# A change to a kernel

A Trainium2 kernel in Tile for eight cores. Each change is traced through the code before it is run; then its result is given, and at the end why.

## The inputs

From the reference program:

~~~python
D_MODEL = 1024
BATCH = 1
SEQ = 512
DEPTH = 1
DA_HEADS = 8
DA_HEAD_DIM = 64
DA_V_DIM = 2 * DA_HEAD_DIM
DA_QK = DA_HEADS * 2 * DA_HEAD_DIM
DA_WIDTH = DA_HEADS * DA_V_DIM
DN_HEADS = 8
DN_KEY_DIM = 128
DN_VAL_DIM = 128
DN_QK = DN_HEADS * DN_KEY_DIM
DN_WIDTH = DN_HEADS * DN_VAL_DIM
DN_CONV = 4
DN_CHUNK = 64
MEM_LEN = 256
CA_HEADS = 4
CA_HEAD_DIM = 256
CA_WIDTH = CA_HEADS * CA_HEAD_DIM
N_BRANCH = 3
BRANCH_WIDTH = 1024
D_FF = 4 * D_MODEL
REL_BUCKETS = 32
REL_MAX_EXACT = 16
REL_MAX_DIST = 128
Q_BLOCK = 128
EPS = 1e-6
IN_SPLITS = (DA_QK, DA_QK, DA_WIDTH,
             DN_QK, DN_QK, DN_WIDTH, DN_WIDTH,
             DN_HEADS, DN_HEADS,
             CA_WIDTH,
             N_BRANCH * D_MODEL)
IN_WIDTH = sum(IN_SPLITS)
SPLIT_IDX = tuple(int(i) for i in np.cumsum(IN_SPLITS)[:-1])
kernel_name = "hybrid_diffattn_gdn_memxattn_gated_merge"
_drawn_inputs = setup_float32
def setup_float32(seed: int = 0) -> dict:
    key = jax.random.key(0)
    ks = jax.random.split(key, 24)
    nrm = jax.random.normal
    f32 = jnp.float32
    return {
        "x": nrm(ks[0], (BATCH, SEQ, D_MODEL), f32),
        "mem": nrm(ks[1], (BATCH, MEM_LEN, D_MODEL), f32),
        "rel_bias": 0.5 * nrm(ks[2], (REL_BUCKETS, DA_HEADS), f32),
        "w_in": nrm(ks[3], (DEPTH, D_MODEL, IN_WIDTH), f32) * D_MODEL ** -0.5,
        "conv_w": nrm(ks[4], (DEPTH, DN_CONV, 2 * DN_QK + DN_WIDTH), f32) * DN_CONV ** -0.5,
        "dn_a_log": jnp.log(jax.random.uniform(ks[5], (DEPTH, DN_HEADS), f32, 1.0, 16.0)),
        "dn_dt_bias": 0.1 * nrm(ks[6], (DEPTH, DN_HEADS), f32),
        "dn_norm_g": 1.0 + 0.1 * nrm(ks[7], (DEPTH, DN_VAL_DIM), f32),
        "da_lambda": 0.1 * nrm(ks[8], (DEPTH, 4, DA_HEAD_DIM), f32),
        "da_subln_g": 1.0 + 0.1 * nrm(ks[9], (DEPTH, DA_V_DIM), f32),
        "mem_norm_g": 1.0 + 0.1 * nrm(ks[10], (DEPTH, D_MODEL), f32),
        "w_mem_kv": nrm(ks[11], (DEPTH, D_MODEL, 2 * CA_WIDTH), f32) * D_MODEL ** -0.5,
        "w_branch": nrm(ks[12], (DEPTH, N_BRANCH, BRANCH_WIDTH, D_MODEL), f32) * BRANCH_WIDTH ** -0.5,
        "w_out": nrm(ks[13], (DEPTH, D_MODEL, D_MODEL), f32) * D_MODEL ** -0.5,
        "ln_mix_pre": 1.0 + 0.1 * nrm(ks[14], (DEPTH, D_MODEL), f32),
        "ln_mix_post": 1.0 + 0.1 * nrm(ks[15], (DEPTH, D_MODEL), f32),
        "ln_ff_pre": 1.0 + 0.1 * nrm(ks[16], (DEPTH, D_MODEL), f32),
        "ln_ff_post": 1.0 + 0.1 * nrm(ks[17], (DEPTH, D_MODEL), f32),
        "w_ff1": nrm(ks[18], (DEPTH, D_MODEL, D_FF), f32) * D_MODEL ** -0.5,
        "w_ff2": nrm(ks[19], (DEPTH, D_FF, D_MODEL), f32) * D_FF ** -0.5,
    }
def setup_float32(seed=0):
    import zlib
    import numpy as np
    out = dict(_drawn_inputs(seed))
    spreads = {}
    factors = {'dn_dt_bias': 36.675,
     'mem_norm_g': 4.746,
     'dn_a_log': 3.177,
     'dn_norm_g': 4.55,
     'da_subln_g': 2.768}
    for name, (base, spread) in spreads.items():
        noise = np.random.default_rng([zlib.crc32(name.encode()), seed]).standard_normal(out[name].shape)
        drawn = base * np.exp(spread * noise) if base else spread * noise
        out[name] = __import__('jax').numpy.asarray(drawn.astype(out[name].dtype))
    for name, factor in factors.items():
        out[name] = (out[name] * factor).astype(out[name].dtype)
    return out
def setup_inputs():
    return {k: jnp.asarray(v).astype(jnp.bfloat16) for k, v in setup_float32(0).items()}
~~~

## The kernel

This version passes the check below. Parts that the changes do not touch are left out, as marked.

~~~python
import math
from contextlib import ExitStack
import numpy as np
import ml_dtypes
import concourse.bass as bass
from concourse import mybir
F32 = mybir.dt.float32
BF = mybir.dt.bfloat16
AF = mybir.ActivationFunctionType
OP = mybir.AluOpType
AX = mybir.AxisListType
ALL8 = ("core_a", "core_b", "hbm")
GROUP = [list(range(8))]
EPS = 1e-6
START_WARM = 40
WARM = 86
WARM_Y = 14
NEG = -1e30
SYNC = mybir.DependencyInfo(mybir.DependencyClass.Sync, mybir.DependencyReason.DATA)
LEVELS = (1, 2, 4, 8, 16, 32, 64)
def input_shard_spec():
    return {
        "rel_bias": (None, ALL8),
        "dn_a_log": (None, ALL8),
        "dn_dt_bias": (None, ALL8),
        "w_ff1": (None, None, ALL8),
    }
def _bucket_of(dist):
    d = np.maximum(dist, 1).astype(np.float32)
    large = 16 + (np.log(d / np.float32(16)) / np.float32(np.log(8.0)) * np.float32(16)).astype(np.int32)
    large = np.minimum(large, 31)
    return np.where(dist < 16, dist, large)
def _consts():
    bf = ml_dtypes.bfloat16
    ident = np.eye(128, dtype=np.float32)
    i = np.arange(128)
    r, c = i[:, None], i[None, :]
    anti = ident[::-1]
    mask_a = np.where(r <= c, 0.0, NEG)
    mask_l = np.where(c < r, 0.0, -NEG)
    lv = []
    for s in LEVELS:
        lv.append(((r // (2 * s) == c // (2 * s)) & ((r // s) % 2 == 1) & ((c // s) % 2 == 0)).astype(np.float32))
    pack = np.concatenate([anti, mask_a, mask_l] + lv, axis=1).astype(bf)
    t = np.arange(640)
    dist = 511 - t
    oh = np.zeros((33, 640), np.float32)
    b = _bucket_of(np.maximum(dist, 0))
    for k in range(640):
        if dist[k] >= 0:
            oh[b[k], k] += 8.0
            oh[31, k] -= 8.0
        else:
            oh[32, k] = NEG
    upper = (r <= c).astype(np.float32)
    return ident.astype(bf), pack, oh.astype(bf), upper
def kernel(tc, ins, outs):
    nc = tc.nc
    V, S, G, PE, SP = nc.vector, nc.scalar, nc.gpsimd, nc.tensor, nc.sync
    ident_np, pack_np, oh_np, upper_np = _consts()
    ident_d = nc.inline_tensor(ident_np, name="c_ident")
    pack_d = nc.inline_tensor(pack_np, name="c_pack")
    oh_d = nc.inline_tensor(oh_np, name="c_oh")
    upper_d = nc.inline_tensor(upper_np, name="c_upper")
    pid = nc.sync.partition_id()
    pidv = nc.vector.partition_id()
    with ExitStack() as ctx:
        wp = ctx.enter_context(tc.tile_pool(name="wp", bufs=1))
        tp = ctx.enter_context(tc.tile_pool(name="tp", bufs=2))
        PSUM = bass.MemoryType.PSUM
        ps = ctx.enter_context(tc.tile_pool(name="ps", bufs=1, space=PSUM))
        p1 = ExitStack()
        sb = p1.enter_context(tc.tile_pool(name="sb", bufs=1))
        def W(shape, name, dt=BF, tag=None):
            return wp.tile(shape, dt, name=name, tag=tag or name)
        def B(shape, name, dt=BF):
            return sb.tile(shape, dt, name=name, tag=name)
        cnt = [0]
        def T(shape, name, dt=F32, bufs=2):
            cnt[0] += 1
            return tp.tile(shape, dt, name=f"{name}_{cnt[0]}", tag=name, bufs=bufs)
        NB = {"pd": 3, "pa": 2, "pw": 1, "pc": 1, "pg": 1}
        def P(shape, dt=F32, tag="pd"):
            cnt[0] += 1
            return ps.tile(shape, dt, name=f"{tag}_{cnt[0]}", tag=tag, bufs=NB[tag])
        ident = W([128, 128], "ident")
        S.dma_start(out=ident[:], in_=ident_d[:, :])
        rows_a = W([8, 128], "rows_a")
        S.dma_start(out=rows_a[:, :], in_=ins["ln_mix_pre"][0].rearrange("(k p) -> k p", p=128))
        x_sb = [W([128, 1024], f"x{t}", tag=f"s{t}") for t in range(4)]
        for t in range(4):
            SP.dma_start(out=x_sb[t][:], in_=ins["x"][0, t * 128:(t + 1) * 128, :])
        rows = W([46, 128], "rows")
        w_in = ins["w_in"][0].rearrange("(k p) n -> p k n", p=128)
        def load_cols(name, off, tag, n=128, mult=128):
            t = W([128, 8, n], name, tag=tag)
            SP.dma_start(out=t[:], in_=w_in[:, :, bass.ds(pid * mult + off, n)])
            return t
        w_k = load_cols("w_k", 4096, "s4")
        wba = W([128, 8, 16], "wba")
        SP.dma_start(out=wba[:], in_=w_in[:, :, 7168:7184])
        wtm = W([128, 8, 130], "wtm", tag="q0")
        SP.dma_start(out=wtm[:, :, 0:128], in_=w_in[:, :, bass.ds(pid * 128 + 2048, 128)])
        SP.dma_start(out=rows[18:30, :],
                     in_=ins["conv_w"][0].rearrange("j (s c) -> (j s) c", s=3)[:, bass.ds(pid * 128, 128)])
        w_q = load_cols("w_q", 3072, "s5")
        w_v = load_cols("w_v", 5120, "s6")
        w_z = load_cols("w_z", 6144, "s11")
        oh = W([33, 640], "oh")
        G.dma_start(out=oh[:], in_=oh_d[:, :])
        rel33 = W([33, 1], "rel33")
        V.memset(rel33[32:33, :], 1.0)
        G.dma_start(out=rel33[0:32, :], in_=ins["rel_bias"][:, :])
        G.dma_start(out=rows[0:8, :], in_=ins["mem_norm_g"][0].rearrange("(k p) -> k p", p=128))
        G.dma_start(out=rows[8:16, :], in_=ins["ln_ff_pre"][0].rearrange("(k p) -> k p", p=128))
        G.dma_start(out=rows[16:17, :], in_=ins["da_subln_g"][:, :])
        G.dma_start(out=rows[17:18, :], in_=ins["dn_norm_g"][:, :])
        G.dma_start(out=rows[30:38, :], in_=ins["ln_mix_post"][0].rearrange("(k p) -> k p", p=128))
        G.dma_start(out=rows[38:46, :], in_=ins["ln_ff_post"][0].rearrange("(k p) -> k p", p=128))
        alog = B([128, 1], "alog")
        G.dma_start(out=alog[:], in_=ins["dn_a_log"][0].partition_broadcast(128))
        dtb = B([128, 1], "dtb")
        G.dma_start(out=dtb[:], in_=ins["dn_dt_bias"][0].partition_broadcast(128))
        upper = B([128, 128], "upper", F32)
        G.dma_start(out=upper[:], in_=upper_d[:, :])
        pack = W([128, 10 * 128], "pack")
        G.dma_start(out=pack[:], in_=pack_d[:, :])
        lamv = W([128, 256], "lamv")
        G.dma_start(out=lamv[:], in_=ins["da_lambda"][0].flatten().partition_broadcast(128))
        w_daq = load_cols("w_daq", 0, "s7")
        w_dak = load_cols("w_dak", 1024, "s8")
        mem_sb = [W([128, 1024], f"mem{t}", tag=f"s{9 + t}") for t in range(2)]
        for t in range(2):
            SP.dma_start(out=mem_sb[t][:], in_=ins["mem"][0, t * 128:(t + 1) * 128, :])
        wm = ins["w_mem_kv"][0].rearrange("(k p) n -> p k n", p=128)
        half_pid = pid // 2
        w_mk = W([128, 8, 256], "w_mk", tag="q1")
        SP.dma_start(out=w_mk[:], in_=wm[:, :, bass.ds(half_pid * 256, 256)])
        w_cq = W([128, 8, 256], "w_cq", tag="q2")
        SP.dma_start(out=w_cq[:], in_=w_in[:, :, bass.ds(half_pid * 256 + 7184, 256)])
        w_mv = W([128, 8, 128], "w_mv", tag="s0")
        SP.dma_start(out=w_mv[:], in_=wm[:, :, bass.ds(pid * 128 + 1024, 128)])
        w_g = [load_cols(f"w_g{i}", 8208 + i * 1024, f"s{1 + i}") for i in range(3)]
        xr = W([64, 1024], "xr", tag="xr")
        SP.dma_start(out=xr[:], in_=ins["x"][0, bass.ds(pid * 64, 64), :])
        wbr = ins["w_branch"][0].rearrange("i (k p) n -> i p k n", p=128)
        w_br = [None, None, None]
        ts = [W([128, 2, 1024], f"w_bra{k}", tag=f"b{k}") for k in range(4)]
        for k in range(4):
            SP.dma_start(out=ts[k][:], in_=wbr[0, :, 2 * k:2 * k + 2, :])
        w_br[0] = [ts[k // 2][:, k % 2, :] for k in range(8)]
        ts = [W([128, 4, 1024], f"w_brc{k}", tag=f"c{k}") for k in range(2)]
        for k in range(4):
            SP.dma_start(out=ts[k // 2][:, 2 * (k % 2):2 * (k % 2) + 2, :], in_=wbr[2, :, 2 * k:2 * k + 2, :])
        w_br[2] = [ts[k // 4][:, k % 4, :] for k in range(8)]
        w_br[1] = []
        for k in range(8):
            t = W([128, 1024], f"w_brb{k}", tag=f"s{4 + k}")
            SP.dma_start(out=t[:], in_=wbr[1, :, k, :])
            w_br[1].append(t[:])
        w_out = W([128, 8, 1024], "w_out")
        w_ov = ins["w_out"][0].rearrange("(k p) n -> p k n", p=128)
        for k in range(0, 8, 2):
            SP.dma_start(out=w_out[:, k:k + 2, :], in_=w_ov[:, k:k + 2, :])
        anti = pack[:, 0:128]
        mask_a = pack[:, 128:256]
        mask_l = pack[:, 256:384]
        lvm = [pack[:, 384 + 128 * i:512 + 128 * i] for i in range(len(LEVELS))]
        S.preload_act_table_set("natural_log_exp_and_others")
        wi = [None]
        def warm(after, n):
            with tc.issue_after(after.ins):
                for _ in range(n):
                    wi[0] = PE.matmul(warm_ps[0][:, 0:128], lhsT=onesb[:], rhs=onesb[:], start=True, stop=True)
        mhalf = W([128, 8], "mhalf", F32)
        V.memset(mhalf[:], -0.5)
        epsb = W([128, 3], "epsb", F32)
        V.memset(epsb[:, 2:3], math.log(EPS))
        V.memset(epsb[:, 0:1], EPS)
        V.memset(epsb[:, 1:2], 4 * EPS)
        ones32 = B([128, 128], "ones32", F32)
        V.memset(ones32[:], 1.0)
        onesb = W([128, 128], "onesb")
        V.memset(onesb[:], 1.0)
        warm_ps = [P([128, 512], tag="pc")]
        for _ in range(START_WARM):
            PE.matmul(warm_ps[0][:, 0:128], lhsT=onesb[:], rhs=onesb[:], start=True, stop=True)
        def rsqrt(out, in_, scale, eps, n, tag="rsq_d"):
            t = T([128, 8], tag)
            V.tensor_scalar(out=t[:, 0:n], in0=in_, scalar1=float(scale), scalar2=float(eps), op0=OP.mult, op1=OP.add)
            return G.tensor_tensor(out=out, in0=t[:, 0:n], in1=mhalf[:, 0:n], op=OP.pow)
        def rsqrt_sum(out, in_, eps):
            n = in_.shape[-1]
            t = T([128, 8], "rsq_s")
            V.tensor_scalar(out=t[:, 0:n], in0=in_, scalar1=eps, scalar2=None, op0=OP.add)
            return G.tensor_tensor(out=out, in0=t[:, 0:n], in1=mhalf[:, 0:n], op=OP.pow)
        def rsqrt_act(out, in_, scale, bias):
            S.activation(out=out, in_=in_, func=AF.Ln, scale=float(scale), bias=bias)
            return S.activation(out=out, in_=out, func=AF.Exp, scale=-0.5)
        pca_ps = P([128, 8], BF, tag="pa")
        PE.transpose(pca_ps[:, :], rows_a[:, :], ident[0:8, 0:8])
        pca = W([128, 8], "pca", F32)
        V.tensor_copy(out=pca[:], in_=pca_ps[:, :])
        ssx = W([128, 4], "ssx", F32)
        rx = W([128, 4], "rx", F32)
        xn = x_sb
        xT = [W([128, 512], f"xT{k}") for k in range(8)]
# ... lines 208 to 222 left out
        S.activation(out=urow[:, 0:512], in_=pr[0:1, :], func=AF.Copy)
        pr = P([128, 128], tag="pa")
        PE.matmul(pr[0:1, :], lhsT=rel33[:], rhs=oh[:, 512:640], start=True, stop=True)
        S.activation(out=urow[:, 512:640], in_=pr[0:1, :], func=AF.Copy)
        R = W([128, 512], "R")
# ... lines 228 to 236 left out
        def proj(w, lo=0, tag="pg", inst=False):
            p = P([128, 512], tag=tag)
            for k in range(8):
                i = PE.matmul(p[:], lhsT=w[:, k, lo:lo + 128], rhs=xT[k][:], start=k == 0, stop=k == 7)
            return (p, i) if inst else p
# ... lines 242 to 247 left out
        V.tensor_copy(out=pcb[:], in_=pcb_ps[:, 0:46])
        V.tensor_copy(out=wtm[:, :, 128:129], in_=wba[:, :, bass.ds(pidv, 1)])
        V.tensor_copy(out=wtm[:, :, 129:130], in_=wba[:, :, bass.ds(pidv + 8, 1)])
# ... lines 251 to 261 left out
        S.activation(out=xc[0][:, 3:515], in_=p[:], func=AF.Copy)
# ... lines 263 to 271 left out
        V.tensor_scalar(out=ba[:, 1, :], in0=ba[:, 1, :], scalar1=dtb[:, 0:1], scalar2=None, op0=OP.add)
        absba = B([128, 8], "absba", F32)
        baf = ba[:].rearrange("p a b -> p (a b)")
        V.scalar_tensor_tensor(out=absba[:], in0=baf, scalar=-1.0, in1=baf, op0=OP.mult, op1=OP.max)
        ealog = B([128, 1], "ealog", F32)
        S.activation(out=ealog[:], in_=alog[:], func=AF.Exp)
        eba = B([128, 8], "eba", F32)
        S.activation(out=eba[:], in_=absba[:], func=AF.Exp, scale=-1.0)
# ... lines 280 to 284 left out
        V.scalar_tensor_tensor(out=lnb[:], in0=ba[:, 0, :], scalar=0.0, in1=lnba[:, 0:4], op0=OP.min, op1=OP.subtract)
        g = B([128, 4], "g", F32)
        V.scalar_tensor_tensor(out=g[:], in0=ba[:, 1, :], scalar=0.0, in1=lnba[:, 4:8], op0=OP.max, op1=OP.add)
        V.tensor_scalar(out=g[:], in0=g[:], scalar1=ealog[:, 0:1], scalar2=-1.0, op0=OP.mult, op1=OP.mult)
# ... lines 289 to 295 left out
        V.tensor_copy(out=gcl[:], in_=gp[:, 0:8])
        gcol, glast = gcl[:, 0:4], gcl[:, 4:8]
        sc_in = B([128, 16], "sc_in", F32)
        V.tensor_copy(out=sc_in[:, 0:8], in_=gcl[:])
        V.tensor_tensor(out=sc_in[:, 8:12], in0=glast, in1=gcol, op=OP.subtract)
        V.tensor_tensor(out=sc_in[:, 12:16], in0=gcol, in1=lnb[:], op=OP.add)
        sce = B([128, 20], "sce", F32)
        S.activation(out=sce[:, 0:16], in_=sc_in[:], func=AF.Exp)
        S.activation(out=sce[:, 16:20], in_=lnb[:], func=AF.Exp)
        e_g, e_last, e_tail, e_bg, beta = (sce[:, 4 * i:4 * i + 4] for i in range(5))
        ngcol = B([128, 4], "ngcol", F32)
        V.tensor_scalar(out=ngcol[:], in0=gcol, scalar1=-1.0, scalar2=None, op0=OP.mult)
# ... lines 308 to 314 left out
        V.tensor_tensor(out=gl[:], in0=gr[:], in1=mask_l.unsqueeze(1).to_broadcast([128, 4, 128]), op=OP.add)
        V.tensor_tensor(out=ga[:], in0=gr[:], in1=mask_a.unsqueeze(1).to_broadcast([128, 4, 128]), op=OP.add)
        e1, e3 = ga, gl
        def bc(a):
            return a.unsqueeze(2).to_broadcast([128, 4, 128])
        hi = []
        def conv(s):
            p = P([128, 4, 128])
            for t in range(4):
                for j in range(4):
                    PE.matmul(p[:, t, :], lhsT=xc[s][:, t * 128 + j:t * 128 + j + 128], rhs=dg[s][:, j, :],
                              start=j == 0, stop=j == 3)
            th = T([128, 4, 128], "th")
            S.activation(out=th[:], in_=p[:], func=AF.Tanh, scale=0.5)
            h = B([128, 4, 128], f"h{s}")
            hi.append(V.scalar_tensor_tensor(out=h[:], in0=th[:], scalar=1.0, in1=p[:], op0=OP.add, op1=OP.mult))
            return h
# ... lines 332 to 346 left out
        def hat(h, i):
            ht = B([128, 4, 128], f"hat{i}")
            V.tensor_tensor(out=ht[:], in0=h[:], in1=bc(rqk[:, i, :]), op=OP.mult)
            return ht
        def tr4(src, name, eng):
            p = P([128, 4, 128], BF)
            for c in range(4):
                PE.transpose(p[:, c, :], src[:, c, :], ident[:])
            o = B([128, 4, 128], name)
            if eng == 0:
                V.tensor_copy(out=o[:], in_=p[:])
            else:
                S.activation(out=o[:], in_=p[:], func=AF.Copy)
            return o
# ... lines 361 to 366 left out
        S.activation(out=xc[2][:, 3:515], in_=p[:], func=AF.Copy)
        hq = conv(1)
        p = proj(w_z, tag="pg")
        S.activation(out=zf[:], in_=p[:], func=AF.Copy)
# ... lines 371 to 383 left out
        V.scalar_tensor_tensor(out=negL[:], in0=p[:], scalar=-1.0, in1=e3[:], op0=OP.mult, op1=OP.mult)
        xi = []
        XX = [B([128, 2, 2, 128], f"XX{h}") for h in range(2)]
        def x_init():
            idb = ident[:].unsqueeze(1).to_broadcast([128, 2, 128])
            for hh in range(2):
                p = P([128, 2, 128])
                for c in range(2):
                    PE.matmul(p[:, c, :], lhsT=nls[0][:, hh * 2 + c, :], rhs=ident[:], start=True, stop=True)
                V.tensor_tensor(out=XX[hh][:, 0], in0=p[:], in1=idb, op=OP.add)
                xi.append(V.tensor_tensor(out=XX[hh][:, 1], in0=nls[0][:, hh * 2:hh * 2 + 2, :], in1=idb, op=OP.add))
# ... lines 395 to 403 left out
        def part(ap, s, odd):
            return ap.rearrange("p c (b two s) -> p (c b) two s", two=2, s=s)[:, :, odd, :]
# ... lines 406 to 433 left out
        V.tensor_scalar(out=nbg[:], in0=e_bg, scalar1=-1.0, scalar2=None, op0=OP.mult)
        hb = B([128, 4], "hb", F32)
        V.tensor_scalar(out=hb[:], in0=beta, scalar1=0.5, scalar2=None, op0=OP.mult)
# ... lines 437 to 455 left out
        V.tensor_tensor(out=aT[:], in0=p[:], in1=e1[:], op=OP.mult)
# ... lines 457 to 466 left out
        def gate(i, tag):
            p = proj(w_g[i], tag=tag)
            last_act.append(S.activation(out=gth[i][:], in_=p[:], func=AF.Tanh, scale=0.5))
# ... lines 470 to 482 left out
        V.tensor_copy(out=sbf[0][:], in_=sp0[:])
        V.tensor_copy(out=sf[:], in_=sp0[:])
# ... lines 485 to 488 left out
        S.activation(out=amT[:], in_=am[:], func=AF.Copy)
# ... lines 490 to 500 left out
        V.tensor_tensor(out=qeT[:], in0=qe[:], in1=qdT[:, 1:4, :], op=OP.add)
        ybT = W([128, 512], "ybT")
        gdn = W([128, 1], "gdn", F32)
        V.tensor_scalar(out=gdn[:], in0=pcb[:, 17:18], scalar1=0.5, scalar2=None, op0=OP.mult)
# ... lines 505 to 509 left out
        S.activation(out=ybT[:], in_=po[:].rearrange("p a b -> p (a b)"), func=AF.Copy)
        gate(0, "pd")
        p1.close()
        late = ctx.enter_context(tc.tile_pool(name="late", bufs=1, reuse_waits="tile"))
        late_tiles = [late.tile([128, 2, 1024], BF, name=f"w2e{i}", tag=f"w2e{i}") for i in range(8)]
        grv = [W([128, 8, 64], f"grv{i}") for i in range(3)]
        yrv = [W([128, 8, 64], f"yrv{i}") for i in range(3)]
        def exchange(pairs, stream=None):
            with tc.collective(replica_groups=GROUP, shared_outs=[dst[:] for _, dst in pairs], sems=len(pairs),
                               stream=stream) as cc:
                for i, (src, dst) in enumerate(pairs):
                    cc.remote_dma_broadcast_einops(dst[:], src[:].rearrange("p (s f) -> p s f", s=8),
                                                   remote_sem=cc.sems[i], rearrange="R p S f -> S p R f")
                for i, (src, dst) in enumerate(pairs):
                    cc.wait_inc(cc.sems[i], 16, acquire=[dst[:]])
        szr = W([128, 8, 64], "szr", tag="hr3")
        def squares(i):
            sq = T([128, 8, 64], "sq", BF)
            return sq, V.tensor_tensor(out=sq[:], in0=yrv[i][:], in1=yrv[i][:], op=OP.mult)
        def head_norm(i, sq, gain, tag, gated=None):
            ss = P([128, 8, 64], tag=tag)
            PE.matmul(ss[:].rearrange("p a b -> p (a b)"), lhsT=onesb[:], rhs=sq[:].rearrange("p a b -> p (a b)"),
                      start=True, stop=True)
            rt = T([128, 8, 64], "th")
            rsqrt_act(rt[:], ss[:], 1.0 / 128, epsb[:, 0:1])
            V.scalar_tensor_tensor(out=yrv[i][:] if gated is None else rt[:], in0=yrv[i][:], scalar=gain[:, 0:1], in1=rt[:],
                                   op0=OP.mult, op1=OP.mult)
            if gated is not None:
                V.tensor_tensor(out=yrv[i][:], in0=rt[:], in1=gated[:], op=OP.mult)
# ... lines 539 to 543 left out
        V.tensor_tensor(out=lam_t[:].rearrange("p (a b) -> p a b", a=2),
                        in0=lamv[:].rearrange("p (a c b) -> p a c b", a=2, c=2)[:, :, 0, :],
                        in1=lamv[:].rearrange("p (a c b) -> p a c b", a=2, c=2)[:, :, 1, :], op=OP.mult)
        V.tensor_reduce(out=lam_s[:], in_=lam_t[:].rearrange("p (a b) -> p a b", a=2), axis=AX.X, op=OP.add)
        lam_e = W([128, 2], "lam_e", F32)
        S.activation(out=lam_e[:], in_=lam_s[:], func=AF.Exp)
        lam_neg = W([128, 1], "lam_neg", F32)
        V.scalar_tensor_tensor(out=lam_neg[:], in0=lam_e[:, 1:2], scalar=-0.2, in1=lam_e[:, 0:1], op0=OP.add,
                               op1=OP.subtract)
# ... lines 553 to 556 left out
        S.activation(out=qz[0:64, 0, :], in_=p[0:64, :], func=AF.Copy)
        S.activation(out=qz[64:128, 1, :], in_=p[64:128, :], func=AF.Copy)
        kda = W([128, 512], "kda")
        p = proj(w_dak, tag="pa")
        S.activation(out=kda[:], in_=p[:], func=AF.Copy)
        yaT = W([128, 512], "yaT")
        gsub = W([128, 1], "gsub", F32)
        V.tensor_scalar(out=gsub[:], in0=pcb[:, 16:17], scalar1=0.8, scalar2=None, op0=OP.mult)
# ... lines 565 to 620 left out
        S.activation(out=mkT[:], in_=p[:], func=AF.Copy)
# ... lines 622 to 626 left out
        S.activation(out=mv[:], in_=p[:], func=AF.Copy)
        cqT = [W([128, 512], f"cqT{j}") for j in range(2)]
        for j in range(2):
            p = proj(w_cq, j * 128)
            S.activation(out=cqT[j][:], in_=p[:], func=AF.Copy)
        da_block(3)
        pn = W([128, 4, 256], "pn")
        def ca_scores(tt):
            p = P([128, 2, 256], tag="pc" if tt == 0 else "pd")
            for j in range(2):
                t = tt * 2 + j
                for kd in range(2):
                    PE.matmul(p[:, j, :], lhsT=cqT[kd][:, t * 128:(t + 1) * 128], rhs=mkT[:, kd, :], start=kd == 0,
                              stop=kd == 1)
            mx = T([128, 2], "mxc")
            V.tensor_reduce(out=mx[:], in_=p[:], axis=AX.X, op=OP.max)
            V.tensor_scalar(out=mx[:], in0=mx[:], scalar1=-0.0625, scalar2=None, op0=OP.mult)
            sm = T([128, 2], "smc")
            pc = T([128, 2, 256], "pc", BF, bufs=1)
            for j in range(2):
                S.activation(out=pc[:, j, :], in_=p[:, j, :], func=AF.Exp, scale=0.0625, bias=mx[:, j:j + 1],
                             accum_out=sm[:, j:j + 1])
            V.reciprocal(out=sm[:], in_=sm[:])
            for j in range(2):
                last = V.tensor_scalar(out=pn[:, tt * 2 + j, :], in0=pc[:, j, :], scalar1=sm[:, j:j + 1], scalar2=None,
                                       op0=OP.mult)
            return last
        ca_scores(0)
        da_block(2)
        pni = ca_scores(1)
        da_block(1)
        with tc.issue_after(pni.ins):
            sqb = squares(1)
        da_block(0)
        pt = P([128, 2, 512], BF, tag="pc")
        for mb in range(2):
            for t in range(4):
                PE.transpose(pt[:, mb, t * 128:(t + 1) * 128], pn[:, t, mb * 128:(mb + 1) * 128], ident[:])
        pcT = W([128, 2, 512], "pcT")
        V.tensor_copy(out=pcT[:, 0], in_=pt[:, 0])
        S.activation(out=pcT[:, 1], in_=pt[:, 1], func=AF.Copy)
        p = P([128, 512], tag="pc")
        for mb in range(2):
            PE.matmul(p[:], lhsT=mv[:, mb, :], rhs=pcT[:, mb, :], start=mb == 0, stop=mb == 1)
        ycT = W([128, 512], "ycT")
        yci = S.activation(out=ycT[:], in_=p[:], func=AF.Copy)
        gate(1, "pg")
        gate(2, "pg")
        with ExitStack() as after:
            for one in last_act:
                after.enter_context(tc.issue_after(one.ins))
            S.preload_act_table_set("natural_log_exp_and_others")
        w1 = [W([128, 512], f"w1_{k}", tag=f"xT{k}") for k in range(8)]
        w2 = [late_tiles[0:4], late_tiles[4:8], [W([128, 2, 1024], f"w2b{k}", tag=f"b{k}") for k in range(4)],
              [W([128, 2, 1024], f"w2q{k}", tag=f"q{k}") for k in range(4)]]
        w2v = ins["w_ff2"][0].rearrange("(r m p) n -> m p r n", p=128, m=4)
        w1v = ins["w_ff1"][0].rearrange("(k p) n -> k p n", p=128)
        paced = []
        def load_w2(i, after=None, js=range(4)):
            for j in js:
                d = SP.dma_start(out=w2[i][j][:], in_=w2v[i, :, 2 * j:2 * j + 2, :])
                first = paced[-2] if len(paced) > 1 else None
                for one in (first, after):
                    if one is not None:
                        tc.add_manual_dep(d.ins, one.ins.name, SYNC, reason="pace of the weight loads")
                paced.append(d)
        load_w2(0, js=(0, 1, 2))
        acc = [None]
        bp = [None] * 3
        def branch(i, halves=1):
            n = 8 // halves
            bp[i] = [P([128, n, 64], tag="pd") for _ in range(halves)]
            for oc in range(8):
                for k in range(8):
                    mi = PE.matmul(bp[i][oc // n][:, oc % n, :], lhsT=w_br[i][k][:, oc * 128:(oc + 1) * 128],
                                   rhs=yrv[i][:, k, :], start=k == 0, stop=k == 7)
                    if i == 2 and oc == 0 and k == 0:
                        load_w2(0, mi, (3,))
                        for kk in range(8):
                            d = SP.dma_start(out=w1[kk][:], in_=w1v[kk])
                            tc.add_manual_dep(d.ins, mi.ins.name, SYNC, reason="weights after the exchange")
                        load_w2(1, mi)
            return mi
        def mixin(i, outs=None):
            t = W([128, 8, 64], f"mixt{i}", F32, tag=("pn", "qz", "pcT")[i])
            n = 8 // len(bp[i])
            for h, p in enumerate(bp[i]):
                sl = slice(n * h, n * h + n)
                V.scalar_tensor_tensor(out=t[:, sl], in0=grv[i][:, sl], scalar=1.0, in1=p[:], op0=OP.add, op1=OP.mult)
                if outs is not None:
                    V.tensor_tensor(out=outs[h][:], in0=acc[0][:, sl], in1=t[:, sl], op=OP.add)
                elif acc[0] is not None:
                    V.tensor_tensor(out=acc[0][:, sl], in0=acc[0][:, sl], in1=t[:, sl], op=OP.add)
            acc[0] = acc[0] or t
        exchange([(gth[0], grv[0]), (gth[1], grv[1]), (ycT, yrv[2]), (gth[2], grv[2]), (yaT, yrv[0])], "y")
        warm_ps[0] = P([128, 512], tag="pa")
        warm(pv[-1], WARM_Y)
        with tc.issue_after(wi[0].ins):
            head_norm(1, sqb[0], gdn, "pg", szr)
        b2 = branch(2)
        mixin(2)
        head_norm(0, squares(0)[0], gsub, "pa")
        branch(1)
        mixin(1)
        branch(0, 2)
        mix = [W([128, 4, 64], f"mix{h}", tag=f"gth{h}") for h in range(2)]
        mixin(0, mix)
        with tc.issue_after(b2.ins):
            xresT = W([128, 8, 64], "xresT")
            xg2 = W([128, 8, 64], "xg2", F32, tag="pack")
            g12 = W([128, 8], "g12", F32)
            G.tensor_tensor(out=g12[:], in0=pcb[:, 30:38], in1=pcb[:, 8:16], op=OP.mult)
            pt = P([128, 8, 64], BF, tag="pg")
            for k in range(8):
                PE.transpose(pt[:, k, :], xr[:, k * 128:(k + 1) * 128], ident[0:64, 0:64])
            S.activation(out=xresT[:], in_=pt[:], func=AF.Copy)
            G.tensor_tensor(out=xg2[:], in0=xresT[:], in1=pcb[:, 8:16].unsqueeze(2).to_broadcast([128, 8, 64]), op=OP.mult)
        def bk(a):
            return a.unsqueeze(1).to_broadcast([128, 8, 64])
        def gk(lo):
            return pcb[:, lo:lo + 8].unsqueeze(2).to_broadcast([128, 8, 64])
        def tok_ssq(src):
            sq = T([128, 8, 64], "sq", BF)
            pp_ = P([128, 64], tag="pw")
            for h in range(2):
                in_ = src[h][:] if isinstance(src, list) else src[:, 4 * h:4 * h + 4]
                S.activation(out=sq[:, 4 * h:4 * h + 4], in_=in_, func=AF.Square)
                for k in range(4 * h, 4 * h + 4):
                    i = PE.matmul(pp_[:], lhsT=onesb[:], rhs=sq[:, k, :], start=k == 0, stop=k == 7)
            return pp_, i
        po = [P([128, 4, 64], tag=t) for t in ("pc", "pg")]
        for kh in range(2):
            for oc in range(8):
                for k in range(4):
                    PE.matmul(po[oc // 4][:, oc % 4, :], lhsT=w_out[:, 4 * kh + k, oc * 128:(oc + 1) * 128],
                              rhs=mix[kh][:, k, :], start=kh == 0 and oc % 4 == 0 and k == 0,
                              stop=kh == 1 and oc % 4 == 3 and k == 3)
        pp_, si = tok_ssq(po)
        r1 = T([128, 64], "rr")
        rsqrt_act(r1[:], pp_[:], 1.0 / 1024, epsb[:, 1:2])
        og = T([128, 8, 64], "th")
        for h in range(2):
            sl = slice(4 * h, 4 * h + 4)
            V.tensor_tensor(out=og[:, sl], in0=po[h][:], in1=g12[:, sl].unsqueeze(2).to_broadcast([128, 4, 64]), op=OP.mult)
        n2 = [W([128, 2, 64], f"n2_{q}") for q in range(4)]
        for q in range(4):
            sl = slice(2 * q, 2 * q + 2)
            with tc.issue_after(n2i.ins) if q else ExitStack():
                V.tensor_tensor(out=og[:, sl], in0=og[:, sl], in1=r1[:].unsqueeze(1).to_broadcast([128, 2, 64]), op=OP.mult)
            n2i = V.tensor_tensor(out=n2[q][:], in0=og[:, sl], in1=xg2[:, sl], op=OP.add)
        n2r = [W([128, 8, 128], f"n2r{q}", tag=f"s{q}") for q in range(4)]
        hid = [W([128, 512], f"hid{m}", tag=("kda", "mkT", "R", "vda")[m]) for m in range(4)]
        hidr = [W([128, 8, 64], f"hidr{m}", tag=("cqT0", "cqT1", "hr2", "hr3")[m]) for m in range(4)]
        with tc.collective(replica_groups=GROUP, shared_outs=[t[:] for t in n2r], sems=4) as cc:
            for q in range(4):
                cc.remote_dma_broadcast_einops(n2r[q][:], n2[q][:].rearrange("p k t -> p (k t)"), remote_sem=cc.sems[q],
                                               repeat="R p f -> S p R f")
            for q in range(4):
                cc.wait_inc(cc.sems[q], 16, acquire=[n2r[q][:]])
        warm_ps[0] = P([128, 512], tag="pa")
        warm(si, WARM)
        pm = [P([128, 512], tag="pd" if m < 3 else "pg") for m in range(4)]
        for ks in ((0, 1), (2, 3), (4, 5, 6, 7)):
            for m in range(4):
                for k in ks:
                    mi = PE.matmul(pm[m][:], lhsT=w1[k][:, m * 128:(m + 1) * 128],
                                   rhs=n2r[k // 2][:, :, k % 2 * 64:(k % 2 + 1) * 64], start=k == 0, stop=k == 7)
                    if m == 0 and k == 0:
                        load_w2(2, mi)
                        load_w2(3, mi)
        for m in range(4):
            rl = T([128, 512], "rl", BF)
            S.activation(out=rl[:], in_=pm[m][:], func=AF.Relu)
            V.tensor_tensor(out=hid[m][:], in0=rl[:], in1=rl[:], op=OP.mult)
        hg = W([128, 8, 64], "hg", F32, tag="pcT")
        with tc.issue_after(n2i.ins):
            for h in range(2):
                sl = slice(4 * h, 4 * h + 4)
                V.tensor_tensor(out=hg[:, sl], in0=po[h][:], in1=gk(30)[:, sl], op=OP.mult)
        hres = W([128, 8, 64], "hres", BF, tag="qz")
        V.tensor_tensor(out=hg[:], in0=hg[:], in1=bk(r1[:]), op=OP.mult)
        V.tensor_tensor(out=hres[:], in0=hg[:], in1=xresT[:], op=OP.add)
        def tok_ssq_col(src):
            sq = T([128, 8, 64], "sq", BF)
            pp_ = P([64, 8], tag="pw")
            for h in range(2):
                in_ = src[h][:] if isinstance(src, list) else src[:, 4 * h:4 * h + 4]
                S.activation(out=sq[:, 4 * h:4 * h + 4], in_=in_, func=AF.Square)
                for k in range(4 * h, 4 * h + 4):
                    PE.matmul(pp_[:, 0:1], lhsT=sq[:, k, :], rhs=onesb[:, 0:1], start=k == 0, stop=k == 7)
            return pp_
        def to_tokens(src):
            pt = P([64, 4, 128], BF)
            for oc in range(4):
                PE.transpose(pt[:, oc, :], src[:, oc, :], ident[:])
            return pt[:].rearrange("p a b -> p (a b)")
        pp_ = tok_ssq_col(hres)
        e2 = W([64, 1], "e2", F32)
        S.activation(out=e2[:], in_=pp_[:, 0:1], func=AF.Ln, scale=1.0 / 1024, bias=epsb[0:64, 0:1])
        S.activation(out=e2[:], in_=e2[:], func=AF.Exp, scale=2.0, bias=epsb[0:64, 2:3])
        hrt = [W([64, 512], f"hrt{h}", tag=f"b{h}_") for h in range(2)]
        with tc.collective(replica_groups=GROUP, shared_outs=[h[:] for h in hidr], sems=4) as cc:
            for m in range(4):
                cc.remote_dma_broadcast_einops(hidr[m][:], hid[m][:].rearrange("p (s f) -> p s f", s=8),
                                               remote_sem=cc.sems[m], rearrange="R p S f -> S p R f")
            for m in range(4):
                cc.wait_inc(cc.sems[m], 16, acquire=[hidr[m][:]])
        pf = [P([128, 4, 64], tag="pa") for _ in range(2)]
        for m, halves in ((0, (range(8),)), (1, (range(8),)), (2, (range(8),)), (3, (range(4), range(4, 8)))):
            for ocs in halves:
                for k in range(8):
                    for oc in ocs:
                        PE.matmul(pf[oc // 4][:, oc % 4, :], lhsT=w2[m][k // 2][:, k % 2, oc * 128:(oc + 1) * 128],
                                  rhs=hidr[m][:, k, :], start=m == 0 and k == 0 and oc % 4 == 0,
                                  stop=m == 3 and k == 7 and oc % 4 == 3)
        for h in range(2):
            V.tensor_copy(out=hrt[h][:], in_=to_tokens(hres[:, 4 * h:4 * h + 4]))
        pp_ = tok_ssq_col(pf)
        r3 = T([64, 1], "r3")
        V.scalar_tensor_tensor(out=r3[:], in0=pp_[:, 0:1], scalar=1.0 / 1024, in1=e2[:], op0=OP.mult, op1=OP.add)
        S.activation(out=r3[:], in_=r3[:], func=AF.Ln)
        S.activation(out=r3[:], in_=r3[:], func=AF.Exp, scale=-0.5)
        fin = [W([64, 512], f"fin{h}", tag=("yaT", "ycT")[h]) for h in range(2)]
        finr = [W([64, 8, 512], f"finr{h}", tag=f"c{h}") for h in range(2)]
        pts = []
        for h in range(2):
            fg = T([128, 4, 64], "ft", BF)
            V.tensor_tensor(out=fg[:], in0=pf[h][:], in1=gk(38)[:, 4 * h:4 * h + 4], op=OP.mult)
            pts.append(to_tokens(fg))
        for h in range(2):
            V.scalar_tensor_tensor(out=fin[h][:], in0=pts[h], scalar=r3[:, 0:1], in1=hrt[h][:], op0=OP.mult, op1=OP.add)
        with tc.collective(replica_groups=GROUP, shared_outs=[t[:] for t in finr], sems=2) as cc:
            for h in range(2):
                cc.remote_dma_broadcast_einops(finr[h][:], fin[h][:], remote_sem=cc.sems[h], repeat="R p f -> S p R f")
            for h in range(2):
                cc.wait_inc(cc.sems[h], 16, acquire=[finr[h][:]])
        ov = outs[0][0].rearrange("(r t) (h f) -> h t r f", t=64, h=2)
        SP.dma_start(out=ov[0], in_=finr[0][:])
        S.dma_start(out=ov[1], in_=finr[1][:])
~~~

## The check

Each version is built for the chip and then run in the instruction-level simulator with its race detector on. The run must end, and the outputs must be finite and agree with the reference within bounds. A version can fail by a data race, a semaphore race, a deadlock, NaN or inf, wrong values, a read of memory that it has not written, or a refusal by the build. The simulator fills memory that was never written with NaN and refuses most reads of bytes that still belong to an earlier tile. Tile gives a tile its slot at its first write; tiles of one tag take their slots in the order in which the code first writes them, while other ready work may be reordered; a deadlock over slots is found when the kernel is built.

## Change 1, to the kernel above

~~~diff
--- before.py
+++ after.py
@@ -4,6 +4,7 @@
 import ml_dtypes
 import concourse.bass as bass
 from concourse import mybir
+from concourse.libnrt import PhysicalAddress, get_dma_mask_from_physical, logical_to_physical_core_id
 F32 = mybir.dt.float32
 BF = mybir.dt.bfloat16
 AF = mybir.ActivationFunctionType
@@ -825,6 +826,9 @@
         S.activation(out=e2[:], in_=pp_[:, 0:1], func=AF.Ln, scale=1.0 / 1024, bias=epsb[0:64, 0:1])
         S.activation(out=e2[:], in_=e2[:], func=AF.Exp, scale=2.0, bias=epsb[0:64, 2:3])
         hrt = [W([64, 512], f"hrt{h}", tag=f"b{h}_") for h in range(2)]
+        finr = [W([64, 8, 512], f"finr{h}", tag=f"c{h}") for h in range(2)]
+        for h in range(2):
+            V.memset(finr[h][:], 0.0)
         with tc.collective(replica_groups=GROUP, shared_outs=[h[:] for h in hidr], sems=4) as cc:
             for m in range(4):
                 cc.remote_dma_broadcast_einops(hidr[m][:], hid[m][:].rearrange("p (s f) -> p s f", s=8),
@@ -847,7 +851,6 @@
         S.activation(out=r3[:], in_=r3[:], func=AF.Ln)
         S.activation(out=r3[:], in_=r3[:], func=AF.Exp, scale=-0.5)
         fin = [W([64, 512], f"fin{h}", tag=("yaT", "ycT")[h]) for h in range(2)]
-        finr = [W([64, 8, 512], f"finr{h}", tag=f"c{h}") for h in range(2)]
         pts = []
         for h in range(2):
             fg = T([128, 4, 64], "ft", BF)
@@ -856,10 +859,18 @@
         for h in range(2):
             V.scalar_tensor_tensor(out=fin[h][:], in0=pts[h], scalar=r3[:, 0:1], in1=hrt[h][:], op0=OP.mult, op1=OP.add)
         with tc.collective(replica_groups=GROUP, shared_outs=[t[:] for t in finr], sems=2) as cc:
-            for h in range(2):
-                cc.remote_dma_broadcast_einops(finr[h][:], fin[h][:], remote_sem=cc.sems[h], repeat="R p f -> S p R f")
-            for h in range(2):
-                cc.wait_inc(cc.sems[h], 16, acquire=[finr[h][:]])
+            for arm in tc.SwitchCoreId([mybir.EngineType.Pool]):
+                rank = arm.logical % 8
+                phys = [logical_to_physical_core_id((arm.logical - rank + r) % 128, arm.node_id_4, trn_type="TRN2")
+                        for r in range(8)]
+                root = PhysicalAddress.from_phys(phys[0], node_id=arm.node_id_4)
+                masks = [get_dma_mask_from_physical(p, phys[0]) for p in phys]
+                for h in range(2):
+                    cc.remote_dma(finr[h][:, rank, :], fin[h][:], remote_sem=cc.sems[h], pid=root.pnc, routing_id=root.rid,
+                                  dma_engine_mask=masks[rank])
+                if rank == 0:
+                    for h in range(2):
+                        cc.wait_inc(cc.sems[h], sum(bin(m).count("1") for m in masks), acquire=[finr[h][:]])
         ov = outs[0][0].rearrange("(r t) (h f) -> h t r f", t=64, h=2)
         SP.dma_start(out=ov[0], in_=finr[0][:])
         S.dma_start(out=ov[1], in_=finr[1][:])
~~~

### Trace

**Step 1. The hunks in order.**
- Import: three names from `concourse.libnrt`; no memory touched.
- Before the `hidr` collective: the `finr` tiles, [64, 8, 512] bf16 under tags `c0` and `c1`, are created earlier, and two `V.memset(finr[h][:], 0.0)` are added.
- After `r3`: the old `finr` creation line goes away.
- Last collective: two `remote_dma_broadcast_einops` and two waits for 16 become a `SwitchCoreId` over Pool. Each arm holds two `cc.remote_dma` towards `phys[0]`. The two waits sit under `if rank == 0:`, with a computed count.
- The two stores to `outs` stay.

**Step 2. Slots of `finr`.** Is there room under `c0` and `c1`, and is the previous tenant finished?
- The tenants are `w_brc0` and `w_brc1`, [128, 4, 1024] bf16, 4 * 1024 * 2 = 8192 bytes per partition. `finr` takes 8 * 512 * 2 = 8192 bytes, so nothing grows.
- The last readers of `w_brc` are the matmuls of `branch(2)`, through `w_br[2][k]`. They need the `"y"` exchange and the `load_w2` transfers, none of which waits on `finr`.
- The order of first writes under each tag remains `w_brc`, then `finr`. Vector's memset waits for a branch that precedes the code producing `n2`, and `branch(2)` does not wait for any later Vector result. No cycle appears.

**Step 3. The memset as an operation.** Each covers 64 partitions from 0, 4096 bf16 elements in SBUF. Vector may write SBUF at any element-aligned address, and zero is exact in bf16. Its Vector neighbours are the `hid` products and the `hres` sum before it and the `hrt` copies after it; none reads `finr`. It costs time only.

**Step 4. Remote writes against the memset on rank 0.** Can core 5 write `finr[h][:, 5, :]` on rank 0 before rank 0 has zeroed it?
- The collective names `shared_outs=[t[:] for t in finr]`. The language exempts a collective's ready signals from `issue_after` because peers wait for them, so a sender waits until the destination core has declared its shared outputs ready.
- That readiness covers `finr`, whose previous access on rank 0 is now the memset.
- There is also a data path: core 5 cannot form `fin` before it has received `hidr` from all eight cores, although that alone would not order rank 0's memset.
- The shared-output declaration is the line that closes this, as far as the printed code shows.

**Step 5. Destinations of the sends, by hand.** For logical core 0, `rank = 0`; the loop gives `phys[0..7]` from `arm.logical - rank + r` = 0..7. `root` is built from `phys[0]`.
- rank 0: writes `finr[h][:, 0, :]` with `pid=root.pnc`, that is, on core 0 itself.
- rank 3: `3 - 3 + r` gives 0..7 again, so `root` is the same core. It writes `[:, 3, :]` on core 0 with `masks[3]`.
- rank 7: `[:, 7, :]` on core 0 with `masks[7]`.
- The slices are [64, 512] on both sides, bf16 to bf16, and the eight are disjoint. SBUF to SBUF is a legal route for DMA.

Every send goes to the root. In the arms of ranks 1 to 7 no line delivers anything to the sender's own `finr`, not even its own slice.

**Step 6. The semaphore count.** Could the wait on rank 0 be met early, or never?
- For each `h`, `cc.sems[h]` on rank 0 receives one DMA from each of eight cores, and the wait is `sum(bin(m).count("1") for m in masks)`, one count per engine in each mask.
- If each engine in a mask posts one increment, the sum is the full total, and the wait is met only when all eight transfers have landed. The Trainium skill on DMA says each participating engine's last descriptor adds 1 after that engine's data. It does not give the increment of a masked remote DMA.
- The old constant 16 agrees with eight senders on two engines each. The values of the masks are not printed, so the agreement stays probable rather than shown.
- `sems[0]` and `sems[1]` are separate, so the two halves cannot fill each other's count. Rank 0's arm issues its own two sends before its waits, so the waits do not block its contribution.

**Step 7. Waits on the other ranks.** Do cores 1 to 7 wait on something that never arrives?
- `if rank == 0:` is a Python condition in each arm, so those arms contain no wait. Their local `sems` receive nothing and nothing stands on them. No hang follows here.
- The removed waits took `acquire=[finr[h][:]]` with them on these ranks. No remote write reaches their `finr`, so no unordered access results.

**Step 8. What the final stores read.** Both `SP.dma_start(out=ov[0], in_=finr[0][:])` and `S.dma_start(out=ov[1], in_=finr[1][:])` lie outside the switch and run on all eight cores. `ov` covers `outs[0][0]`: for each `h`, `t` of 64, `r` of 8, `f` of 512, so 512 tokens by 1024 columns together, the whole result.
- Rank 0: all eight slices hold data after the wait, so its output is complete.
- Rank 1: who wrote `finr[0][:, 1, :]`? Only the memset; its own `fin` went to core 0. It stores zeros for all 512 rows.
- Rank 4: the same, zeros.
- Rank 7: the same, zeros.

The memset makes these reads defined, so neither NaN nor a never-written read appears. Before the change, `repeat="R p f -> S p R f"` brought every core the full result, and each stored the full output.

**Step 9. Does a store of zeros matter?** The reference is not zero: the result contains `hres`, which carries `x`. The code has an `input_shard_spec` but prints no division of the output by core, and every core holds the full `outs[0]` shape. An output held whole on every core has to agree on every core; seven would differ by their whole value. It would be harmless only if core 0's copy alone were compared, which no printed line says.

**Step 10. Legality of the new names.** `SwitchCoreId`, `remote_dma` with `routing_id` and `dma_engine_mask`, and a wait inside an arm are builder interfaces whose checks are not printed. The operands are SBUF tiles, and the issuing engine is Pool, which can start DMAs. A refusal is possible, but no line points to one.

**Step 11. Weighing.** Slots, bytes, order of memset and arrivals, and absence of a hang are accounted for, with the mask counts and builder checks unconfirmed. The definite effect is that cores 1 to 7 store finite zeros in place of the result, on every schedule. The forecast is wrong values. The main doubt is whether only core 0's output is compared; in that case the riskiest access would be the remote write into `finr`, closed by `shared_outs` and the summed wait.

Verdict before the run: it gives wrong values (chance of passing: 33 in 100).

### Result

The version passed the check.

## Why change 1 passed

A near version read memory that it had not written, or went out of bounds:

~~~text
concourse.bass_interp.WorkerFailure: Worker process crashed during simulation: 6 (exit code 1), 8 (exit code 1)
Worker 6 raised RuntimeError: Attempt to read data for sbuf tensor finr1_2106 (id: 291) accessed memory that's potentially conflicting with
- w_brc1_188 (line 76, id: 42)
(The other workers' errors are in this exception's `raised`, and on stderr.)
~~~

From that version to this one:

~~~diff
--- before.py
+++ after.py
@@ -827,4 +827,7 @@
         S.activation(out=e2[:], in_=e2[:], func=AF.Exp, scale=2.0, bias=epsb[0:64, 2:3])
         hrt = [W([64, 512], f"hrt{h}", tag=f"b{h}_") for h in range(2)]
+        finr = [W([64, 8, 512], f"finr{h}", tag=f"c{h}") for h in range(2)]
+        for h in range(2):
+            V.memset(finr[h][:], 0.0)
         with tc.collective(replica_groups=GROUP, shared_outs=[h[:] for h in hidr], sems=4) as cc:
             for m in range(4):
@@ -849,5 +852,4 @@
         S.activation(out=r3[:], in_=r3[:], func=AF.Exp, scale=-0.5)
         fin = [W([64, 512], f"fin{h}", tag=("yaT", "ycT")[h]) for h in range(2)]
-        finr = [W([64, 8, 512], f"finr{h}", tag=f"c{h}") for h in range(2)]
         pts = []
         for h in range(2):
~~~

The weakest place is on cores 1 to 7. Every `cc.remote_dma(finr[h][:, rank, :], ...)` targets `phys[0]`, so nothing remote reaches their `finr`, yet `S.dma_start(out=ov[1], in_=finr[1][:])` reads all of `finr[1]` on every core, as the store of `ov[0]` reads `finr[0]`.

The added `V.memset(finr[h][:], 0.0)` keeps that read legal. It is the first local write of `finr`, after `w_brc` under tags `c0` and `c1`. Without it, worker 6 read `finr1` over bytes still belonging to `w_brc1`. The message does not name the instruction, but the store of `ov[1]` is the only line that reads `finr[1]`. This is the checker's rule on an earlier tile's bytes.

On core 0 the eight slices are disjoint, `shared_outs` holds the sends behind the memset, and the stores wait for the summed count through `acquire=[finr[h][:]]`. `cc.wait_inc` itself executes nothing. A dependent after the join waits for the largest total over the arms, and the join pads the arms that announce nothing, so the other ranks' stores do not hang.

Those cores then store zeros. The pass implies that their copies do not have to match the reference; likely only core 0's is compared. No printed line states this.

On a chip. No chip run of this version is shown, and a pass in the simulator leaves that open.

The trace in hindsight. Step 9 went wrong: "An output held whole on every core has to agree on every core". That comparison rule was assumed. The check says only that "the outputs" agree with the reference, while the diff gathers to `phys[0]` alone, puts the wait under `if rank == 0:` and zeroes `finr` elsewhere. That shape pointed to an output taken from one core, a case step 9 itself raised and set aside. Step 8's finding of zeros was right, and so was its statement that the memset makes the reads defined.

Three smaller claims were false. Step 2 said the matmuls of `branch(2)` need the `load_w2` transfers; the dependency runs the other way, through `load_w2(0, mi, (3,))` and `load_w2(1, mi)`. Step 6 credited issue order for the waits not blocking rank 0's sends, but `wait_inc` only declares a count. Step 7 said nothing stands on the other ranks' semaphores; the stores after the join do, and the join's padding meets them.

To carry over. When an all-core gather becomes a gather to one core, check that every tile still read on the other cores has a local write first, and establish which core's output is compared before calling their contents wrong.
